# A change to a kernel

A Trainium2 kernel in raw Bass. Each change is traced through the code before it is run; then its result is given, and at the end why.

## The inputs

From the reference program:

~~~python
D_MODEL = 1024
BATCH = 1
SEQ = 512
DEPTH = 2
DEC_BATCH = 8
DEC_SEQ = 16
PAST_LEN = 256
CHUNK = 64
EPS = 1e-6
N_EVEN = (DEPTH + 1) // 2
N_ODD = DEPTH // 2
A_HEADS = 4
A_DK = 128
A_DV = 128
A_KW = A_HEADS * A_DK
A_VW = A_HEADS * A_DV
B_HEADS = 4
B_DK = 128
B_DV = 128
B_KW = B_HEADS * B_DK
B_VW = B_HEADS * B_DV
ROPE_BASE = 10000.0
IN0_WIDTH = 2 * A_KW + 2 * A_VW + 2 * B_KW + 2 * B_VW
MIX_WIDTH = A_VW + B_VW
C_HEADS = 4
C_INNER = 2 * D_MODEL
C_DH = C_INNER // C_HEADS
C_CONV = 4
C_BLOCK = 4
C_NBLK = C_INNER // C_BLOCK
D_FF = -(-8 * D_MODEL // (3 * 256)) * 256
kernel_name = 'hybrid_hgrn2_retnet_mlstm_stream_step'
_drawn_inputs = setup_inputs
def setup_inputs(seed: int = 0) -> dict:
    key = jax.random.key(seed)
    ks = iter(jax.random.split(key, 48))
    f32 = jnp.float32
    nrm = lambda shape, scale: scale * jax.random.normal(next(ks), shape, f32)
    gain = lambda shape: 1.0 + 0.05 * jax.random.normal(next(ks), shape, f32)
    return {
        'x_prompt': nrm((BATCH, SEQ, D_MODEL), 1.0),
        'x_sample': nrm((DEC_BATCH, DEC_SEQ, D_MODEL), 1.0),
        'state_hgrn': nrm((N_EVEN, DEC_BATCH, A_HEADS, A_DK, A_DV), 0.5),
        'state_ret': nrm((N_EVEN, DEC_BATCH, B_HEADS, B_DK, B_DV), 0.5),
        'state_mlstm_c': nrm((N_ODD, DEC_BATCH, C_HEADS, C_DH, C_DH), 0.1),
        'state_mlstm_n': nrm((N_ODD, DEC_BATCH, C_HEADS, C_DH), 0.1),
        'state_mlstm_m': nrm((N_ODD, DEC_BATCH, C_HEADS), 1.0),
        'state_conv': nrm((N_ODD, DEC_BATCH, C_CONV - 1, C_INNER), 1.0),
        'norm_mix': gain((DEPTH, D_MODEL)),
        'norm_ffn': gain((DEPTH, D_MODEL)),
        'norm_final': gain((D_MODEL,)),
        'w_in0': nrm((N_EVEN, D_MODEL, IN0_WIDTH), D_MODEL ** -0.5),
        'lb_logits': nrm((N_EVEN + 1, A_KW), 0.5),
        'hgrn_norm': gain((N_EVEN, A_DV)),
        'ret_norm': gain((N_EVEN, B_DV)),
        'w_out0': nrm((N_EVEN, MIX_WIDTH, D_MODEL), MIX_WIDTH ** -0.5),
        'w_up1': nrm((N_ODD, D_MODEL, 2 * C_INNER), D_MODEL ** -0.5),
        'conv_w': nrm((N_ODD, C_CONV, C_INNER), C_CONV ** -0.5),
        'conv_b': nrm((N_ODD, C_INNER), 0.02),
        'w_q1': nrm((N_ODD, C_NBLK, C_BLOCK, C_BLOCK), C_BLOCK ** -0.5),
        'w_k1': nrm((N_ODD, C_NBLK, C_BLOCK, C_BLOCK), C_BLOCK ** -0.5),
        'w_v1': nrm((N_ODD, C_NBLK, C_BLOCK, C_BLOCK), C_BLOCK ** -0.5),
        'w_ig': nrm((N_ODD, 3 * C_INNER, C_HEADS), (3 * C_INNER) ** -0.5),
        'b_ig': nrm((N_ODD, C_HEADS), 0.1),
        'w_fg': nrm((N_ODD, 3 * C_INNER, C_HEADS), (3 * C_INNER) ** -0.5),
        'b_fg': jnp.linspace(3.0, 6.0, C_HEADS, dtype=f32)[None, :] + nrm((N_ODD, C_HEADS), 0.1),
        'mlstm_norm': gain((N_ODD, C_DH)),
        'mlstm_skip': gain((N_ODD, C_INNER)),
        'w_down1': nrm((N_ODD, C_INNER, D_MODEL), C_INNER ** -0.5),
        'w_ffn_gate': nrm((DEPTH, D_MODEL, D_FF), D_MODEL ** -0.5),
        'w_ffn_up': nrm((DEPTH, D_MODEL, D_FF), D_MODEL ** -0.5),
        'w_ffn_down': nrm((DEPTH, D_FF, D_MODEL), D_FF ** -0.5),
    }
def setup_inputs(seed=0):
    import zlib
    import numpy as np
    out = dict(_drawn_inputs(seed))
    spreads = {}
    factors = {'mlstm_norm': 2.968, 'mlstm_skip': 4.634}
    for name, (base, spread) in spreads.items():
        noise = np.random.default_rng([zlib.crc32(name.encode()), seed]).standard_normal(out[name].shape)
        drawn = base * np.exp(spread * noise) if base else spread * noise
        out[name] = __import__('jax').numpy.asarray(drawn.astype(out[name].dtype))
    for name, factor in factors.items():
        out[name] = (out[name] * factor).astype(out[name].dtype)
    return out
~~~

## The kernel

This version passes the check below. Parts that the changes do not touch are left out, as marked.

~~~python
from contextlib import ExitStack
import concourse.bass as bass
from concourse import mybir
F32 = mybir.dt.float32
F32R = mybir.dt.float32r
U8 = mybir.dt.uint8
ACT = mybir.ActivationFunctionType
ALU = mybir.AluOpType
P = 128
D = 1024
SEQ, NB, TS = 512, 8, 16
NP = SEQ // P
# ... lines 13 to 28 left out
LEVELS = (1, 2, 4, 8, 16, 32, 64)
# ... lines 30 to 44 left out
CON = {}
_at = 0
for _name, _n in (("ones", 128), ("eps", 1), ("ident", 128), ("perm", 128), ("reset", T), ("ind", 8), ("tail", 8),
                  ("glast", 8), ("bd", 128), ("caus", 256), ("sel", 512)):
    CON[_name] = _at
    _at += _n
N_CON = _at
class Steps:
    def __init__(self, sem, names, base=0):
        self.sem, self.names, self.n, self.base = sem, {x: i + 1 for i, x in enumerate(names)}, len(names), base
    def at(self, name, r=0):
        return r * self.n + self.base + self.names[name]
    def rounds(self, r):
        return r * self.n + self.base
def trunk(nc, io):
    ctx = ExitStack()
    with ctx:
        sem = lambda name: ctx.enter_context(nc.semaphore(name))
        top = [16512]
        def sb(name, shape, dt=F32, at=None):
            n = mybir.dt.size(dt)
            for x in shape[1:]:
                n *= x
            n = (n + 31) // 32 * 32
            if at is None:
                off = top[0]
                top[0] += n
            else:
                off = at[0]
                at[0] += n
            assert top[0] <= 229312, (name, top[0])
            return nc.alloc_sbuf_tensor_at(name, shape, dt, offset=off)
# ... lines 77 to 88 left out
        con = sb("con", [P, N_CON])
        at_m = top[0]
        masks = sb("masks", [P, len(LEVELS), P], U8)
        eps = con[:, CON["eps"]:CON["eps"] + 1]
        ident = con[:, CON["ident"]:CON["ident"] + P]
        ones = con[:, CON["ones"]:CON["ones"] + P]
        perm = con[:, CON["perm"]:CON["perm"] + P]
        reset = con[:, CON["reset"]:CON["reset"] + T]
        at_r = top[0]
        a0, r0 = [at_a], [at_r]
# ... lines 99 to 101 left out
        ga = {x: sb(f"a_{x}", [P, T], at=a0) for x in ("f", "k", "b", "eb", "q", "kh", "att")}
# ... lines 103 to 108 left out
        bst = sb("bst", [P, P], at=a0)
        ast = sb("ast", [P, P], at=a0)
        mid = [sb(f"mid{t}", [P, P], at=a0) for t in range(NP - 1)]
        lbt = sb("lbt", [P, 5, H], at=a0)
        assert a0[0] <= at_a + 2 * 16 * T * 4, a0[0] - at_a
        gb = {x: sb(f"b_{x}", [P, T], at=r0) for x in ("q", "k", "t", "kt", "vt")}
        ga["kt"] = sb("a_kt", [P, T], at=r0)
        ga["vt"] = sb("a_vt", [P, T], at=r0)
# ... lines 117 to 122 stand in the diff
        nacc = sb("nacc", [P, T], at=n0)
        rstd = sb("rstd", [P, T], at=n0)
        ntmp = [sb(f"ntmp{s}", [P, T], at=n0) for s in range(4)]
        ffg = ntmp[0:2]
        ffs = [sb(f"ffs{s}", [P, T], at=n0) for s in range(2)]
        fft = [sb(f"fft{s}", [P, T], at=n0) for s in range(2)]
        yt = ntmp + ffs + fft
        psd = [ctx.enter_context(nc.psum_tensor(f"psd{s}", [P, 2, 512], F32)) for s in range(2)]
        psm = ctx.enter_context(nc.psum_tensor("psm", [P, 4, 512], F32))
# ... lines 132 to 147 left out
        def pe_dense(pe, n, g, hi, lo, k0=0, nk=8, first=True, last=True, ready=None, between=None,
# ... lines 149 to 155 left out
            for k in ks:
# ... lines 157 to 164 left out
                st, en = first and k == ks[0], last and not more and k == ks[-1]
                pe.matmul(o0, wh, x0, start=st, stop=False)
                pe.matmul(o1, wh, x1, start=st, stop=False)
# ... lines 168 to 177 left out
        class Norm:
# ... lines 179 to 217 left out
            def low_raw(self, v, k):
# ... lines 219 to 221 left out
                one = lambda x: x[:, bass.ds(k, 1), :].rearrange("p a c -> p (a c)")
                v.scalar_tensor_tensor(one(self.raw[1]), one(xT), par[:, bass.ds(self.gain + k, 1)],
# ... lines 224 to 227 left out
            def add(self, v, k, s):
# ... lines 229 to 232 left out
                v.tensor_tensor(nacc[:], nacc[:], sq[s][:], ALU.add).then_inc(self.acc_done, 1)
            def vec(self, v):
                if self.own_sum:
                    self.begin(v)
                    for k in range(KD):
                        self.add(v, k, k % 2)
# ... lines 239 to 302 left out
        raw3 = xh, xl
        norm3 = Norm("n3", PAR["ffn"] + 8, G_N3, U_FF1, lambda k: left(G_DN1 + k), raw=raw3)
        normf = Norm("nf", PAR["final"], G_NF, None, lambda k: left(G_NF - 8 + k), final=True)
        NL = len(LEVELS)
        z_done = Steps(sem("z_done"), ["aq", "af", "ai", "ag", "bq", "bk", "bv", "bg"])
        lv = [("p", l) for l in range(NL + 1)]
        aV = Steps(sem("aV"), ["f", "k", "b", "q", "dk0", "dk1", "kh"]
                   + [x for l in range(NL) for x in ((("d1", l), ("d0", l)))][:2] + [("cp", 0)]
                   + [x for l in range(NL) for x in (
# ... lines 312 to 322 stand in the diff
        b_out = sem("b_out")
        lb_done = sem("lb_done")
        lb_act = sem("lb_act")
        cp_turn = sem("cp_turn")
        bank = [psm[:, i, :] for i in range(4)]
        def tt(i):
            return slice(i * P, (i + 1) * P)
        def a_pe_level(pe, h, l):
            if l == 0:
# ... lines 332 to 340 left out
            for t in range(tiles):
                lhs = ga["k"][:, tt(t)] if l == 0 else qk[(l - 1) % 2][:, tt(t)]
                rhs = zq[:, tt(t)] if l == 0 else lhs
                o = b0[:, tt(t)] if t < NP else b1[:, 0:P]
                mm = pe.matmul(o, lhs, rhs, start=True, stop=True)
            mm.then_inc(aP.sem, 1)
        def pe_turn(pe, src, b0, b1, done):
            for t in range(NP + 1):
                o = b0[:, tt(t)] if t < NP else b1[:, 0:P]
                mm = pe.transpose(o, src[:, tt(t)], ident)
            mm.then_inc(done, 1)
        def pe_states(pe, h, g, PS, VS, kt_at, SS, att, q):
            pe.wait_ge(SS.sem, SS.at(kt_at, h))
            for t in range(NP):
                mm = pe.matmul(bank[2 + t % 2][:, tt(t // 2)], g["kt"][:, tt(t)], g["vt"][:, tt(t)], start=True,
                               stop=True)
            mm.then_inc(PS.sem, 1)
            for t in range(NP):
                pe.matmul(bank[0][:, tt(t)], g["vt"][:, tt(t)], att[:, tt(t)], start=(t == 0), stop=False,
                          skip_group_check=True)
            for t in range(1, NP):
                pe.wait_ge(VS.sem, VS.at(f"S{t - 1}", h))
                mm = pe.matmul(bank[0][:, tt(t)], mid[t - 1][:], q[:, tt(t)], start=False, stop=(t == NP - 1),
                               skip_group_check=True)
            mm.then_inc(PS.sem, 1)
        def pe_sample(pe, h, g, PS, VS, smp, s_in, att, q):
# ... lines 367 to 374 stand in the diff
                          skip_group_check=True)
            mm = pe.matmul(bank[1][:, 0:P], g["vt"][:, tt(NP)], att[:, tt(NP)], start=False, stop=True,
                           skip_group_check=True)
            mm.then_inc(PS.sem, 1)
        def pe_headnorm(pe, h, PS, SS, src):
            pe.wait_ge(SS.sem, SS.at("sq", h))
            pe.matmul(bank[2][:, 0:HT], ones, src[:, 0:HT], start=True, stop=True)
            pe.matmul(bank[3][:, 0:HT], ones, src[:, HT:T], start=True, stop=True).then_inc(PS.sem, 1)
        def a_pe_turns(pe, h):
            pe.wait_ge(aV.sem, aV.at(("cp", NL - 1), h))
            pe_turn(pe, zi, bank[0], bank[1], aP.sem)
            pe.wait_ge(aV.sem, aV.at(("cp", NL), h))
            pe_turn(pe, ga["kh"], bank[2], bank[3], aP.sem)
        def a_pe_head(pe, h):
            pe_states(pe, h, ga, aP, aV, "kt", aS, ga["att"], ga["q"])
        def a_pe_tail(pe, h):
            pe.wait_ge(aV.sem, aV.at("S3", h))
            pe_sample(pe, h, ga, aP, aV, asmp, a_in, ga["att"], ga["q"])
        def a_pe_norm(pe, h):
            pe_headnorm(pe, h, aP, aS, ga["kh"])
        def b_pe_rot(pe, h):
            pe.wait_ge(z_done.sem, z_done.at("bk", h))
            pe.matmul(bank[0][:, 0:HT], perm, zbq[:, 0:HT], start=True, stop=True)
            pe.matmul(bank[1][:, 0:HT], perm, zbq[:, HT:T], start=True, stop=True).then_inc(bP.sem, 1)
            pe.wait_ge(aS.sem, aS.at("lnr", h))
            pe.matmul(bank[2][:, 0:HT], perm, zbk[:, 0:HT], start=True, stop=True)
            pe.matmul(bank[3][:, 0:HT], perm, zbk[:, HT:T], start=True, stop=True).then_inc(bP.sem, 1)
        def b_pe_turns(pe, h):
            pe.wait_ge(z_done.sem, z_done.at("bv", h))
            pe.wait_ge(bV.sem, bV.at("sq", h))
            pe_turn(pe, zbv, bank[0], bank[1], bP.sem)
        def b_pe_turn_k(pe, h):
            pe.wait_ge(bV.sem, bV.at("k", h))
            pe_turn(pe, gb["k"], bank[2], bank[3], bP.sem)
        def b_pe_scores(pe, h):
            pe.wait_ge(bS.sem, bS.at("vt", h))
            for t in range(NP + 1):
                o = bank[0][:, tt(t)] if t < NP else bank[1][:, 0:P]
                mm = pe.matmul(o, gb["k"][:, tt(t)], gb["q"][:, tt(t)], start=True, stop=True)
            mm.then_inc(bP.sem, 1)
        def b_pe_states(pe, h):
            pe.wait_ge(bV.sem, bV.at("qh1", h))
            pe_states(pe, h, gb, bP, bV, "kt1", bS, gb["t"], gb["q"])
        def b_pe_tail(pe, h):
            pe.wait_ge(bV.sem, bV.at("S3", h))
            pe_sample(pe, h, gb, bP, bV, bsmp, b_in, gb["t"], gb["q"])
        def b_pe_norm(pe, h):
            pe_headnorm(pe, h, bP, bS, gb["k"])
# ... lines 423 to 426 left out
        def a_vec_gates(v, h):
            lbh, omh = lbt[:, 3, bass.ds(h, 1)], lbt[:, 4, bass.ds(h, 1)]
            v.wait_ge(z_done.sem, z_done.at("af", h))
            v.tensor_scalar(ga["f"][:], zf[:], omh, lbh, ALU.mult, ALU.add).then_inc(aV.sem, 1)
            v.wait_ge(aV.sem, aV.at("f", h))
            v.tensor_scalar(ga["k"][:], ga["f"][:], -1.0, 1.0, ALU.mult, ALU.add).then_inc(aV.sem, 1)
            v.wait_ge(aS.sem, aS.at("ln", h))
            v.tensor_tensor_scan(ga["b"][:], reset, ga["f"][:], 0.0, ALU.mult, ALU.add).then_inc(aV.sem, 1)
            v.wait_ge(aS.sem, aS.at("eb", h))
            v.tensor_tensor(ga["q"][:], zq[:], ga["eb"][:], ALU.mult).then_inc(aV.sem, 1)
            for lo, n, w in ((0, NP, P), (SEQ, NB, TS)):
                b = seqs(ga["b"], lo, n, w)
                v.tensor_tensor(seqs(ga["kh"], lo, n, w), b[:, :, w - 1:w].broadcast_to([P, n, w]), b,
# ... lines 440 to 444 left out
        def a_vec_diff(v, h, l):
# ... lines 446 to 449 left out
            mid = b[:, :, 0, m - 1:m].broadcast_to([P, n, m])
# ... lines 451 to 454 left out
        def a_vec_qk(v, h, l):
# ... lines 456 to 459 left out
            if l >= 2:
                v.wait_ge(aP.sem, aP.at(("p", l - 1), h))
            v.tensor_tensor(o[:, :, 1, :], four(zq)[:, :, 1, :], g[:, :, 1, :], ALU.mult).then_inc(aV.sem, 1)
            v.tensor_tensor(o[:, :, 0, :], four(ga["k"])[:, :, 0, :], g[:, :, 0, :], ALU.mult).then_inc(aV.sem, 1)
        def a_vec_take(v, h, l):
            b0, b1 = 2 * (l % 2), 2 * (l % 2) + 1
            att = ga["att"]
            v.wait_ge(aP.sem, aP.at(("p", l), h))
            if l == 0:
                v.tensor_tensor(seqs(att, 0, NP, P), bank[b0].rearrange("p (n w) -> p n w", w=P),
                                ident.unsqueeze(1).broadcast_to([P, NP, P]), ALU.mult)
                v.tensor_tensor(att[:, SEQ:T], bank[b1][:, 0:P], ident, ALU.mult).then_inc(aV.sem, 1)
# ... lines 472 to 475 left out
            if LEVELS[l - 1] < TS:
                v.copy_predicated(att[:, SEQ:T], mk, bank[b1][:, 0:P])
            v.copy_predicated(seqs(att, 0, NP, P), mk.unsqueeze(1).broadcast_to([P, NP, P]),
# ... lines 479 to 483 left out
        def a_vec_levels(v, h):
            a_vec_take(v, h, 1)
            for l in range(1, NL):
                a_vec_qk(v, h, l)
                if l + 1 < NL:
                    a_vec_diff(v, h, l + 1)
                a_vec_take(v, h, l + 1)
        def vec_prompt_states(v, h, PS, VS, S, out, decay):
            v.wait_ge(PS.sem, PS.at("st", h))
            for t in range(NP):
                src = bank[2 + t % 2][:, tt(t // 2)]
                if t == 0:
                    v.tensor_copy(mid[0][:], src).then_inc(VS.sem, 1)
                    continue
                v.wait_ge(VS.sem, VS.at(f"S{t - 1}", h))
                if t == NP - 1 and (not isinstance(h, int) or h):
                    v.wait_ge(out, 16 * (2 * h))
# ... lines 501 to 510 stand in the diff
            vec_mask_v(v, h, ga, aV, aS)
            if beside is not None:
                beside()
            v.wait_ge(aP.sem, aP.at("oS", h))
            dec = seqs(ga["eb"], SEQ, NB, TS)[:, :, TS - 1:TS].broadcast_to([P, NB, P])
# ... lines 516 to 523 stand in the diff
            v.wait_ge(aV.sem, aV.at("u1", h))
            v.tensor_scalar(mix[:, bass.ds(h, 1), :].rearrange("p a c -> p (a c)"), ga["att"][:],
                            par[:, PAR["hgrn"]:PAR["hgrn"] + 1], None, ALU.mult).then_inc(aV.sem, 1)
            v.wait_ge(aS.sem, aS.at("r", h))
            v.wait_ge(aV.sem, aV.at("mixg", h))
            m = mix[:, bass.ds(h, 1), :].rearrange("p a c -> p (a c)")
            v.tensor_tensor(m, m, ga["kh"][:], ALU.mult).then_inc(aV.sem, 1)
        def b_vec_rot(v, h):
            for z, o, b0, st in ((zbq, gb["q"], 0, ("tq", "sq", "pq")), (zbk, gb["k"], 2, ("tk", "sk", "pk"))):
# ... lines 533 to 535 left out
                v.wait_ge(bP.sem, bP.at(st[2], h))
                v.tensor_tensor(two(gb["t"][:]), psm[:, b0:b0 + 2, 0:HT], two(sin[:]), ALU.mult).then_inc(bV.sem, 1)
                v.wait_ge(bV.sem, bV.at(st[1], h))
                v.tensor_tensor(o[:], o[:], gb["t"][:], ALU.add).then_inc(bV.sem, 1)
                v.wait_ge(bV.sem, bV.at("q" if b0 == 0 else "k", h))
        def b_vec_scores(v, h):
            v.wait_ge(bP.sem, bP.at("att", h))
            v.wait_ge(b_in, 16 * 3 * (h + 1))
            v.tensor_tensor(seqs(gb["t"], 0, NP, P), bank[0].rearrange("p (n w) -> p n w", w=P),
                            dret[:, 0:1, :].broadcast_to([P, NP, P]), ALU.mult).then_inc(bV.sem, 1)
            v.tensor_tensor(gb["t"][:, SEQ:T], bank[1][:, 0:P], dret[:, 1, :], ALU.mult).then_inc(bV.sem, 1)
            v.tensor_tensor(seqs(gb["q"], 0, NP, P), seqs(gb["q"], 0, NP, P),
                            win[:, 0:1, :].broadcast_to([P, NP, P]), ALU.mult).then_inc(bV.sem, 1)
            v.tensor_tensor(gb["q"][:, SEQ:T], gb["q"][:, SEQ:T], win[:, 1, :], ALU.mult).then_inc(bV.sem, 1)
        def b_vec_states(v, h):
            vec_prompt_states(v, h, bP, bV, bst, b_out,
                              lambda t: con[:, bass.ds(CON["glast"] + 2 * h, 1)])
# ... lines 553 to 560 stand in the diff
        def b_vec_mix(v, h):
            v.wait_ge(bS.sem, bS.at("sq", h))
            v.wait_ge(z_done.sem, z_done.at("bg", h))
            v.scalar_tensor_tensor(gb["t"][:], gb["t"][:], par[:, PAR["ret"]:PAR["ret"] + 1], zbg[:], ALU.mult,
                                   ALU.mult).then_inc(bV.sem, 1)
            v.wait_ge(bV.sem, bV.at("mixn", h))
            v.wait_ge(bS.sem, bS.at("r", h))
            v.tensor_tensor(mix[:, bass.ds(h + 4, 1), :].rearrange("p a c -> p (a c)"), gb["t"][:], gb["k"][:],
                            ALU.mult).then_inc(bV.sem, 1)
        def in0_evac(a, h, j):
# ... lines 571 to 574 left out
            if again:
                user = {"aq": (aV, ("qk1", NL - 1)), "af": (aV, "f"), "ai": (aP, "vt"), "ag": (aV, "u1"),
                        "bq": (bV, "k"), "bk": (bV, "k"), "bv": (bP, "vt"), "bg": (bV, "mixg")}[name]
                a.wait_ge(user[0].sem, user[0].at(user[1], h - 1))
                if name == "bk":
                    a.wait_ge(bP.sem, bP.at("pk", h - 1))
                if name == "bq":
                    a.wait_ge(bP.sem, bP.at("pq", h - 1))
                if name == "aq":
                    a.wait_ge(aP.sem, aP.at(("p", 0), h - 1))
# ... lines 585 to 603 left out
        def act_turned(a, h, dst, b0, PS, SS, name, scales=(1.0, 1.0), steps=1):
            a.wait_ge(PS.sem, PS.at(name, h))
# ... lines 606 to 609 left out
        def a_act_turns(a, h):
            act_turned(a, h, ga["vt"], 0, aP, aS, "vt")
            act_turned(a, h, ga["kt"], 2, aP, aS, "kt")
        def act_headnorm(a, h, PS, VS, SS, src, buf):
            a.wait_ge(VS.sem, VS.at("u1", h))
            a.activation(buf[:], src[:], ACT.Square).then_inc(SS.sem, 1)
            ln_exp_set(a)
            a.wait_ge(PS.sem, PS.at("n", h))
# ... lines 618 to 620 left out
        def a_act_norm(a, h):
            act_headnorm(a, h, aP, aV, aS, ga["att"], ga["kh"])
        def b_act_turns(a, h):
            act_turned(a, h, gb["vt"], 0, bP, bS, "vt")
            tail = lambda i: con[:, bass.ds(CON["tail"] + 2 * h + i, 1)]
            act_turned(a, h, gb["kt"], 2, bP, bS, "kt", (tail(0), tail(1)), 2)
        def b_act_norm(a, h):
            act_headnorm(a, h, bP, bV, bS, gb["t"], gb["k"])
# ... lines 629 to 689 left out
        NOFF = NP * (NP - 1) // 2
        att = sb("att", [P, T + NOFF * P], at=r3)
# ... lines 692 to 709 left out
        class MLstm:
            def __init__(self):
# ... lines 712 to 721 left out
                self.gP = Steps(sem("m_gP"), ["gate", "sel", "a"])
                self.gS = Steps(sem("m_gS"), ["pre", "abs", "exp", "ln", "E", "W", "a"])
                self.gV = Steps(sem("m_gV"), ["f", "i", "lf", "b", "i2", "l2", "lm", "ix", "lx", "m", "M", "a",
                                              "w0", "w1", "w2", "mo0", "mo1", "cpo", "cso"])
                kts, units = range(KH), range(NB)
                self.P = Steps(sem("m_P"), [(x, k) for k in kts for x in ("qk", "v", "tk")]
# ... lines 728 to 732 left out
                self.V = Steps(sem("m_V"), [(x, k) for k in kts for x in ("v", "x")]
                               + [("qh", 0), ("qh", 1)] + [("ex", t) for t in tiles5]
                               + [("qh", 2), "wl0", "wl1", "att", ("qh", 3), "dec0", "dec1", "w2", "w3", "w4"]
# ... lines 736 to 739 left out
                self.S = Steps(sem("m_S"), [(x, k) for k in kts for x in ("k", "x", "q", "tk")]
# ... lines 741 to 743 left out
                self.G = Steps(sem("m_G"), [("h", k) for k in range(1, KH)] + [("s", k) for k in range(1, KH)] + ["sD"])
                self.PT = Steps(sem("m_PT"), ["tok", "sumS", "varS"])
                self.VT = Steps(sem("m_VT"), [("ln", k) for k in kts] + [("sk", 0), ("sk", 1), "xcS", ("sk", 2), ("sk", 3)]
                                + [("lnS", k) for k in kts] + [("skS", k) for k in kts])
                self.ST = Steps(sem("m_ST"), ["numS", "sqS", "lnvS", "rsS"] + [("hi", k) for k in kts] + ["hiS"])
                self.GT = Steps(sem("m_GT"), [("z", k) for k in kts] + [("lo", k) for k in kts] + ["zS", "loS"])
                self.B = sem("m_B")
                self.X = sem("m_X")
# ... lines 752 to 762 left out
            def evac_x(self, a, i, s):
                g = G_UP1 + Z_RAW + s
                a.wait_ge(pe_unit, U_UP1 + Z_RAW + 2 * i + s + 1)
                dst = xp[:, bass.ds(2 * i + s, 1), :].rearrange("p a c -> p (a c)")
# ... lines 767 to 808 left out
            def act(self, a):
# ... lines 810 to 862 left out
                a.activation(t1[:], t1[:], ACT.Ln, bias=con[0:H, CON["ones"]:CON["ones"] + 1]).then_inc(S_.sem, 1)
# ... lines 864 to 902 left out
                link(v.tensor_reduce(odd[:], con[:, CON["ind"]:CON["ind"] + NB].rearrange("p (j o) -> p o j", o=2),
                                     mybir.AxisListType.X, ALU.add))
# ... lines 905 to 907 left out
                link(v.tensor_copy(n_smp[:, 1:1 + NB], con[:, CON["ind"]:CON["ind"] + NB]))
# ... lines 909 to 918 left out
            def vec(self, v):
# ... lines 920 to 944 left out
                st = lambda r: r[:, SEQ:T].rearrange("p (b c) -> p b c", c=TS)
# ... lines 946 to 949 left out
                v.tensor_scalar(fgr[:], pM[0][0:H, 0:T], gsm[:, 1:2], None, ALU.add).then_inc(V_.sem, 1)
                v.tensor_scalar(igr[:], pM[1][0:H, 0:T], gsm[:, 0:1], None, ALU.add).then_inc(V_.sem, 1)
# ... lines 952 to 954 left out
                v.tensor_tensor_scan(bro[:], reset[0:H, :], fgr[:], 0.0, ALU.mult, ALU.add).then_inc(V_.sem, 1)
                v.tensor_copy(i2[:], igr[:]).then_inc(V_.sem, 1)
                v.tensor_copy(l2[:], fgr[:]).then_inc(V_.sem, 1)
                v.tensor_tensor(mo[:, 0:NB].unsqueeze(2), first(fgr), m0, ALU.add).then_inc(V_.sem, 1)
                v.wait_ge(V_.sem, V_.at("lm"))
                v.tensor_tensor(first(i2), first(i2), mo[:, 0:NB].unsqueeze(2), ALU.max).then_inc(V_.sem, 1)
                v.memset(first(l2), NEVER).then_inc(V_.sem, 1)
                v.wait_ge(V_.sem, V_.at("lx"))
                v.tensor_tensor_scan(mro[:], l2[:], i2[:], 0.0, ALU.add, ALU.max).then_inc(V_.sem, 1)
# ... lines 964 to 972 left out
                v.tensor_tensor(st(rowW), st(rowM), m0.broadcast_to([H, NB, TS]), ALU.add).then_inc(V_.sem, 1)
                v.tensor_copy(mo[:, 0:1], mro[:, SEQ - 1:SEQ]).then_inc(V_.sem, 1)
                v.tensor_copy(mo[:, 1:1 + NB].unsqueeze(2), st(mro)[:, :, TS - 1:TS]).then_inc(V_.sem, 1)
# ... lines 976 to 1051 left out
            def pe_tokens(self, pe, h, k, between=None):
# ... lines 1053 to 1059 left out
                if k == 0:
                    pe.wait_ge(self.X, h + 1)
# ... lines 1062 to 1070 left out
                pe.transpose(bank[3][:, tt(0)], kT[:, k, tt(NP)], ident).then_inc(P_.sem, 1)
# ... lines 1072 to 1082 left out
            def pe_tail_var(self, pe, h):
# ... lines 1084 to 1086 left out
                pe.matmul(bank[2][:, P:2 * P], ones, att[:, SEQ:T], start=False, stop=True).then_inc(self.PT.sem, 1)
# ... lines 1088 to 1109 left out
            def pe_head(self, pe, h):
# ... lines 1111 to 1144 left out
                for f in range(KH):
                    for c in range(NP):
                        pe.matmul(U[f][:, tt(c)], vtok[:, c, tt(f)], att[:, tt(c)], start=(c == 0), stop=(c == 0),
                                  skip_group_check=True)
# ... lines 1149 to 1157 left out
                for c in range(NP - 1):
                    mm = pe.matmul(B[0][:, P * (c + 1):SEQ], ones, part[c], start=False, stop=(c == NP - 2),
                                   skip_group_check=True)
# ... lines 1161 to 1179 left out
            def pe_normalisers(self, pe, h):
                P_, V_, S_ = self.P, self.V, self.S
                for c in range(NP):
                    mm = pe.matmul(bank[1][GW * c:GW * (c + 1), :], n_one, ktok[:, c, :], start=True, stop=c > 0,
                                   skip_group_check=True)
# ... lines 1185 to 1206 left out
            def blocks(self, pool, h, k):
# ... lines 1208 to 1210 left out
                for j in range(3):
                    w = wqkv[:, j, KH * h + k:KH * h + k + 1, :]
                    pool.tensor_tensor(blk[k % 2][:, j, :].rearrange("p (b o) -> p b o", o=4),
                                       con[:, CON["bd"]:CON["bd"] + P].rearrange("p (b o) -> p b o", o=4),
                                       w.broadcast_to([P, P // 4, 4]), ALU.mult).then_inc(self.B, 1)
            def vec_head(self, v, h):
                P_, V_, S_, T_ = self.P, self.V, self.S, self.VT
                for k in range(KH):
                    v.wait_ge(P_.sem, P_.at(("v", k), h))
                    v.tensor_copy(vtok[:, 0:NP, tt(k)], B[2].rearrange("p (t c) -> p t c", c=P)).then_inc(V_.sem, 1)
# ... lines 1221 to 1241 left out
                v.tensor_copy(wl[:, 0:NP].unsqueeze(2), seqs(att, 0, NP, P)[:, :, P - 1:P]).then_inc(V_.sem, 1)
# ... lines 1243 to 1246 left out
                v.tensor_tensor(att[:, 0:T], att[:, 0:T], pD[0][:, 0:T], ALU.mult).then_inc(V_.sem, 1)
# ... lines 1248 to 1265 left out
                for u in range(NB):
                    self.vec_beside(v, h, u)
                    o, k = self.unit(u)
                    for j in range(KH):
                        v.wait_ge(P_.sem, P_.at(("su", u, j), h))
                        C, b = Cs[HOME[h][u]][:, j, :], NP + 2 * j + o
                        v.scalar_tensor_tensor(C, C, dec[:, b:b + 1], U[j], ALU.mult, ALU.add).then_inc(V_.sem, 1)
            def vec_beside(self, v, h, u):
                P_, V_, S_ = self.P, self.V, self.S
                ns = nS[:, h, :, :]
                if u == 0:
                    v.tensor_tensor(rt[:].rearrange("p k (b c) -> p k b c", c=TS),
                                    qT[:, :, SEQ:T].rearrange("p k (b c) -> p k b c", c=TS),
                                    ns.unsqueeze(3).broadcast_to([P, KH, NB, TS]), ALU.mult).then_inc(V_.sem, 1)
# ... lines 1280 to 1282 left out
                elif u == 1:
                    v.wait_ge(S_.sem, S_.at("dnS", h))
                    both = bank[0][:, P:P + NW * KH].rearrange("p (k b) -> p k b", b=NW)
                    v.tensor_copy(nP[:, h, :].unsqueeze(2), both[:, :, 0:1]).then_inc(V_.sem, 1)
# ... lines 1287 to 1292 left out
                elif u == 3:
                    v.wait_ge(P_.sem, P_.at("sum", h))
                    for k in range(KH):
                        hk = hb[:, KH * h + k, 0:SEQ]
                        v.scalar_tensor_tensor(hk, B[0], -1.0 / DH, hk, ALU.mult, ALU.add).then_inc(V_.sem, 1)
# ... lines 1298 to 1303 left out
            def vec_skip(self, v, h, ks):
                for k in ks:
                    ft = KH * h + k
                    v.wait_ge(self.VT.sem, self.VT.at(("ln", k), h))
                    v.scalar_tensor_tensor(xc[:, ft, 0:SEQ], xc[:, ft, 0:SEQ], par[:, PAR["skip"] + ft:PAR["skip"] + ft + 1],
                                           hb[:, ft, 0:SEQ], ALU.mult, ALU.add).then_inc(self.VT.sem, 1)
            def vec_center_s(self, v, h):
                hs = hb[:, KH * h:KH * (h + 1), SEQ:T]
                v.wait_ge(self.PT.sem, self.PT.at("sumS", h))
                v.scalar_tensor_tensor(hs, bank[2][:, 0:P].unsqueeze(1).broadcast_to([P, KH, P]), -1.0 / DH, hs, ALU.mult,
                                       ALU.add).then_inc(self.VT.sem, 1)
            def vec_skip_s(self, v, h):
# ... lines 1316 to 1320 left out
                for k in range(KH):
                    ft = KH * h + k
                    v.wait_ge(self.VT.sem, self.VT.at(("lnS", k), h))
                    v.scalar_tensor_tensor(xc[:, ft, SEQ:T], xc[:, ft, SEQ:T], par[:, PAR["skip"] + ft:PAR["skip"] + ft + 1],
                                           hb[:, ft, SEQ:T], ALU.mult, ALU.add).then_inc(self.VT.sem, 1)
# ... lines 1326 to 1340 left out
            def act_streams(self, a, h):
                x = xp[:, KH * h:KH * (h + 1), NCONV - 1 + SEQ:XW].rearrange("p k (b c) -> p k b c", c=XS)
                a.activation(xs[:].rearrange("p k (b c) -> p k b c", c=TS), x[:, :, :, NCONV - 1:XS], ACT.Copy)\
                    .then_inc(self.X, 1)
            def act_head(self, a, h):
# ... lines 1346 to 1366 left out
                a.activation(att[:, 0:T], att[:, 0:T], ACT.Exp).then_inc(S_.sem, 1)
# ... lines 1368 to 1387 left out
                a.activation(att[:, 0:SEQ], B[0], ACT.Abs).then_inc(S_.sem, 1)
# ... lines 1389 to 1395 left out
                a.activation(att[:, SEQ:T], bank[0][:, 0:P], ACT.Abs).then_inc(S_.sem, 1)
# ... lines 1397 to 1402 left out
                for c0, c1 in ((0, SEQ), (SEQ, T)):
                    a.activation(att[:, c0:c1], att[:, c0:c1], ACT.Square, scale=DSCALE).then_inc(S_.sem, 1)
# ... lines 1405 to 1416 left out
                a.wait_ge(P_.sem, P_.at("R", h))
# ... lines 1418 to 1452 left out
            def pool_head(self, pool, h):
# ... lines 1454 to 1477 left out
                for k in range(1, KH):
# ... lines 1479 to 1481 left out
                    pool.tensor_tensor(one, one, kT[:, k, 0:SEQ], ALU.add).then_inc(G_.sem, 1)
                pool.wait_ge(G_.sem, G_.at(("s", KH - 1), h))
                pool.wait_ge(S_.sem, S_.at("D", h))
                pool.tensor_tensor(one, one, att[:, 0:SEQ], ALU.add).then_inc(G_.sem, 1)
# ... lines 1486 to 1605 left out
        def vec_residual(v, units, g0, norm=None):
            if norm is not None:
                norm.begin(v)
            def tile(i, s):
                v.wait_ge(pe_unit, units[0] + units[1] * (2 * i + s + 1))
                x = xT[:, bass.ds(2 * i + s, 1), :].rearrange("p a (c d) -> p (a c) d", c=2)
                v.tensor_tensor(x, x, psd[(g0 + s) % 2][:, :, 0:HT], ALU.add).then_inc(evac[(g0 + s) % 2], 1)
# ... lines 1613 to 1627 left out
        class FeedForward:
# ... lines 1629 to 1638 left out
            def act(self, a):
                for f, before, u, g in self.parts():
                    with a.Fori(0, f // 2) as i:
                        for s in range(2):
# ... lines 1643 to 1648 left out
                            a.activation(self.h[0][:, bass.ds(2 * i + s, 1), :].rearrange("p a c -> p (a c)"), fft[s][:],
                                         ACT.Copy).then_inc(self.hi, 1)
            def vec(self, v):
                v.wait_ge(self.norm.std_done, 2)
                for f, before, u, g in self.parts():
                    with v.Fori(0, f // 2) as i:
                        for s in range(2):
# ... lines 1656 to 1666 left out
                            one = lambda x: x[:, bass.ds(2 * i + s, 1), :].rearrange("p a c -> p (a c)")
# ... lines 1668 to 1686 left out
        def _(sp):
# ... lines 1688 to 1690 left out
            first = CON["ident"]
            sp.dma_start(con[:, 0:first], io["con"][:, 0:first]).then_inc(con_in, 16)
# ... lines 1693 to 1697 left out
            sp.dma_start(con[:, first:], io["con"][:, first:]).then_inc(con_all, 16)
            def stream(u0, u1, shift=0):
                with sp.Fori(u0 // 2, u1 // 2) as i:
                    for s in range(2):
                        sp.wait_ge(w_split, 2 * i + s - 1)
                        sp.dma_start(wraw[s][:], io["w"][bass.ds(2 * i + s + shift, 1)].rearrange("a p k c -> p (a k) c"))\
# ... lines 1704 to 1741 left out
        def _(a):
            def load_head(h):
# ... lines 1744 to 1746 left out
                a.dma_start(asmp[:], io["st_hgrn"][bass.ds(h, 1)].rearrange("a p b v -> p (a b) v")).then_inc(a_in, 16)
                a.dma_start(bsmp[:], io["st_ret"][bass.ds(h, 1)].rearrange("a p b v -> p (a b) v")).then_inc(b_in, 16)
                a.dma_start(dret[:], io["dret"][bass.ds(h, 1)].rearrange("a p b v -> p (a b) v")).then_inc(b_in, 16)
                a.dma_start(win[:], io["win"][bass.ds(h, 1)].rearrange("a p b v -> p (a b) v")).then_inc(b_in, 16)
            def store_a(h):
                a.wait_ge(aV.sem, aV.at("Sa1", h))
                a.dma_start(io["hgrn_p"][bass.ds(h, 1)].rearrange("a p v -> p (a v)"), ast[:]).then_inc(a_out, 16)
                a.dma_start(io["hgrn_s"][bass.ds(h, 1)].rearrange("a p b v -> p (a b) v"), asmp[:]).then_inc(a_out, 16)
            def store_b(h):
                a.wait_ge(bV.sem, bV.at("Sa1", h))
                a.dma_start(io["ret_p"][bass.ds(h, 1)].rearrange("a p v -> p (a v)"), bst[:]).then_inc(b_out, 16)
                a.dma_start(io["ret_s"][bass.ds(h, 1)].rearrange("a p b v -> p (a b) v"), bsmp[:]).then_inc(b_out, 16)
            a.wait_ge(con_in, 16 * 2)
            norm0.act(a)
            for r in range(2):
                a.wait_ge(lb_done, 2)
# ... lines 1763 to 1765 left out
            a.dma_start(vmask[:, 0:NL, :], io["masks"]).then_inc(tab_in, 16)
# ... lines 1767 to 1826 left out
        def _(v):
# ... lines 1828 to 1830 left out
            v.tensor_tensor(lbt[:, 0, :], lg[:, 0, :], lg[:, 1, :], ALU.max).then_inc(lb_done, 1)
            v.wait_ge(lb_done, 1)
            v.tensor_tensor(lbt[:, 1:3, :], lg, lbt[:, 0:1, :].broadcast_to([P, 2, H]), ALU.subtract)\
                .then_inc(lb_done, 1)
            v.wait_ge(lb_act, 2)
            v.tensor_tensor(lbt[:, 0, :], lbt[:, 1, :], lbt[:, 2, :], ALU.add).then_inc(lb_done, 1)
            v.wait_ge(lb_done, 3)
            v.reciprocal(lbt[:, 0, :], lbt[:, 0, :]).then_inc(lb_done, 1)
            v.wait_ge(lb_done, 4)
            v.tensor_tensor(lbt[:, 3, :], lbt[:, 1, :], lbt[:, 0, :], ALU.mult).then_inc(lb_done, 1)
            v.wait_ge(lb_done, 5)
            v.tensor_scalar(lbt[:, 4, :], lbt[:, 3, :], -1.0, 1.0, ALU.mult, ALU.add).then_inc(lb_done, 1)
            v.wait_ge(lb_done, 6)
# ... lines 1844 to 1850 stand in the diff
                    b_vec_rot(v, h - 1)
                    b_vec_scores(v, h - 1)
                    b_vec_states(v, h - 1)
                    vec_mask_v(v, h - 1, gb, bV, bS)
                a_vec_gates(v, h)
                a_vec_diff(v, h, 0)
                if prev:
                    b_vec_tail(v, h - 1)
                a_vec_first_level(v, h)
# ... lines 1860 to 1887 left out
            for k in range(KD):
# ... lines 1889 to 1891 left out
                v.tensor_tensor(x, x, psd[(G_DN1 + k) % 2][:, :, 0:HT], ALU.add).then_inc(evac[(G_DN1 + k) % 2], 1)
                norm3.low_raw(v, k)
                norm3.add(v, k, k % 2)
# ... lines 1895 to 1984 left out
def _constants():
    import numpy as np
    f = np.float32
    con = np.zeros((P, N_CON), f)
    con[:, CON["ident"]:CON["ident"] + P] = np.eye(P)
    con[:, CON["ones"]:CON["ones"] + P] = 1
# ... lines 1991 to 1995 left out
    con[:, CON["perm"]:CON["perm"] + P] = perm
# ... lines 1997 to 1999 left out
    con[:, CON["reset"]:CON["reset"] + T] = ~start
    con[:, CON["ind"]:CON["ind"] + NB] = np.arange(P)[:, None] // TS == np.arange(NB)
    lg = np.log1p(-np.exp2(-5.0 - np.arange(H)))
    i = np.arange(P)
    for h in range(H):
        con[:, CON["tail"] + 2 * h] = np.exp(lg[h] * (P - 1 - i))
        con[:, CON["tail"] + 2 * h + 1] = np.exp(lg[h] * (TS - 1 - i % TS))
        con[:, CON["glast"] + 2 * h] = np.exp(lg[h] * P)
        con[:, CON["glast"] + 2 * h + 1] = np.exp(lg[h] * TS)
    con[:, CON["eps"]] = EPS
    con[:, CON["bd"]:CON["bd"] + P] = i[:, None] // 4 == i // 4
    s, j = i[:, None], i[None, :]
    same = s // TS == j // TS
    con[:, CON["caus"]:CON["caus"] + P] = np.where(s <= j, 0, NEVER)
    con[:, CON["caus"] + P:CON["caus"] + 2 * P] = np.where((s <= j) & same, 0, NEVER)
    for h in range(H):
        con[h, CON["sel"] + h * P:CON["sel"] + (h + 1) * P] = 1
# ... lines 2017 to 2030 left out
    return {"con": con, "masks": masks, "dret": dret, "win": win, "cos": np.cos(ang).astype(f),
# ... lines 2032 to 2034 left out
    def tiles(w, order=None):
# ... lines 2036 to 2048 left out
        out, at = [], 0
# ... lines 2050 to 2073 left out
    more = {"wgx": wgx, "wqkv": wqkv, "gsm": gsm, "st_n": st_n, "st_c": st_c, "conv": conv}
# ... lines 2075 to 2103 left out
~~~

## The check

Each version is built for the chip and then run in the instruction-level simulator with its race detector on. The run must end, and the outputs must be finite and agree with the reference within bounds. A version can fail by a data race, a semaphore race, a deadlock, NaN or inf, wrong values, a read of memory that it has not written, or a refusal by the build. The simulator fills memory that was never written with NaN and refuses most reads of bytes that still belong to an earlier tile.

## Change 1, to the kernel above

~~~diff
--- before.py
+++ after.py
@@ -117,6 +117,8 @@
         asmp = sb("asmp", [P, NB, P], at=r0)
         bsmp = sb("bsmp", [P, NB, P], at=r0)
         vmask = sb("vmask", [P, NB, P], at=r0)
+        vpar = vmask[:, 0:2, :]
+        even = sb("even", [P, 2], at=r0)
         assert r0[0] <= 229312, r0[0]
         n0 = [at_r]
         sq = [sb(f"sq{s}", [P, T], at=n0) for s in range(2)]
@@ -312,11 +314,11 @@
                        [("qk1", l), ("qk0", l)] + ([("d1", l + 1), ("d0", l + 1)] if l + 1 < NL else []) + [("cp", l + 1)])]
                    + ["S0", "S1", "S2", "S3", "vm", "Sd", "Sa0", "Sa1", "u0", "u1", "mixg", "mixn"])
         aS = Steps(sem("aS"), ["ln", "eb", "ek"] + [("g", l) for l in range(NL)] + ["vt", "kt", "sq", "lnr", "r"])
-        aP = Steps(sem("aP"), [("p", l) for l in range(NL + 1)] + ["vt", "kt", "st", "o", "s0", "s1", "oS", "n"])
+        aP = Steps(sem("aP"), [("p", l) for l in range(NL + 1)] + ["vt", "kt", "st", "o", "s0", "s1", "s2", "s3", "oS", "n"])
         bV = Steps(sem("bV"), ["tq", "sq", "q", "tk", "sk", "k", "d0", "d1", "qh0", "qh1",
                    "S0", "S1", "S2", "S3", "vm", "Sa0", "Sa1", "u0", "u1", "mixn", "mixg"])
         bS = Steps(sem("bS"), ["vt", "kt0", "kt1", "sq", "lnr", "r"])
-        bP = Steps(sem("bP"), ["pq", "pk", "vt", "kt", "att", "st", "o", "s0", "s1", "oS", "n"])
+        bP = Steps(sem("bP"), ["pq", "pk", "vt", "kt", "att", "st", "o", "s0", "s1", "s2", "s3", "oS", "n"])
         a_in = sem("a_in")
         b_in = sem("b_in")
         a_out = sem("a_out")
@@ -367,8 +369,13 @@
             pe.wait_ge(s_in, 16 * (h + 1))
             pe.wait_ge(VS.sem, VS.at("vm", h))
             for r in range(2):
-                pe.matmul(bank[2 + r], g["kt"][:, tt(NP)], vmask[:, 4 * r:4 * r + 4, :].rearrange("p b v -> p (b v)"),
-                          start=True, stop=True).then_inc(PS.sem, 1)
+                if r:
+                    pe.wait_ge(PS.sem, PS.at("s1", h))
+                for j in (2 * r, 2 * r + 1):
+                    own = slice(32 * j, 32 * (j + 1))
+                    pe.matmul(bank[2 + j % 2][:, 2 * P * r:2 * P * (r + 1)], g["kt"][own, tt(NP)],
+                              vpar[own].rearrange("p o v -> p (o v)"), start=True, stop=True,
+                              skip_group_check=True).then_inc(PS.sem, 1)
             for b in range(NB):
                 c = b * TS
                 pe.matmul(bank[1][:, c:c + TS], smp[:, b, :], q[:, SEQ + c:SEQ + c + TS], start=(b == 0), stop=False,
@@ -501,10 +508,11 @@
                 dst = mid[t] if t < NP - 1 else S
                 v.scalar_tensor_tensor(dst[:], mid[t - 1][:], decay(t), src, ALU.mult, ALU.add).then_inc(VS.sem, 1)
         def vec_mask_v(v, h, g, VS, SS):
-            ind = con[:, CON["ind"]:CON["ind"] + NB]
             v.wait_ge(SS.sem, SS.at("vt", h))
-            v.tensor_tensor(vmask[:], g["vt"][:, tt(NP)].unsqueeze(1).broadcast_to([P, NB, P]),
-                            ind.unsqueeze(2).broadcast_to([P, NB, P]), ALU.mult).then_inc(VS.sem, 1)
+            v.tensor_tensor(vpar, g["vt"][:, tt(NP)].unsqueeze(1).broadcast_to([P, 2, P]),
+                            even[:].unsqueeze(2).broadcast_to([P, 2, P]), ALU.mult).then_inc(VS.sem, 1)
+        def of_bank(smp, r):
+            return smp[:].rearrange("p (g r o) v -> p r g (o v)", g=2, r=2)[:, r]
         def a_vec_states(v, h):
             vec_prompt_states(v, h, aP, aV, ast, a_out, lambda t: ga["eb"][:, t * P + P - 1:t * P + P])
         def a_vec_tail(v, h, beside=None):
@@ -516,8 +524,8 @@
             v.tensor_tensor(asmp[:], asmp[:], dec, ALU.mult).then_inc(aV.sem, 1)
             v.wait_ge(aV.sem, aV.at("Sd", h))
             for r in range(2):
-                s = asmp[:, 4 * r:4 * r + 4, :].rearrange("p b v -> p (b v)")
-                v.tensor_tensor(s, s, bank[2 + r], ALU.add).then_inc(aV.sem, 1)
+                s = of_bank(asmp, r)
+                v.tensor_tensor(s, s, bank[2 + r].rearrange("p (g c) -> p g c", g=2), ALU.add).then_inc(aV.sem, 1)
             v.wait_ge(z_done.sem, z_done.at("ag", h))
             v.tensor_tensor(ga["att"][:, 0:SEQ], bank[0], zg[:, 0:SEQ], ALU.mult).then_inc(aV.sem, 1)
             v.tensor_tensor(ga["att"][:, SEQ:T], bank[1][:, 0:P], zg[:, SEQ:T], ALU.mult).then_inc(aV.sem, 1)
@@ -553,8 +561,9 @@
         def b_vec_tail(v, h):
             v.wait_ge(bP.sem, bP.at("oS", h))
             for r in range(2):
-                s = bsmp[:, 4 * r:4 * r + 4, :].rearrange("p b v -> p (b v)")
-                v.scalar_tensor_tensor(s, s, con[:, bass.ds(CON["glast"] + 2 * h + 1, 1)], bank[2 + r], ALU.mult,
+                s = of_bank(bsmp, r)
+                v.scalar_tensor_tensor(s, s, con[:, bass.ds(CON["glast"] + 2 * h + 1, 1)],
+                                       bank[2 + r].rearrange("p (g c) -> p g c", g=2), ALU.mult,
                                        ALU.add).then_inc(bV.sem, 1)
             v.tensor_copy(gb["t"][:, 0:SEQ], bank[0]).then_inc(bV.sem, 1)
             v.tensor_copy(gb["t"][:, SEQ:T], bank[1][:, 0:P]).then_inc(bV.sem, 1)
@@ -1844,7 +1853,9 @@
             v.wait_ge(con_all, 16)
             v.wait_ge(tab_in, 16 * 3)
             v.tensor_copy(masks[:], vmask[:, 0:NL, :]).then_inc(lb_done, 1)
-            v.wait_ge(lb_done, 7)
+            v.tensor_reduce(even[:], con[:, CON["ind"]:CON["ind"] + NB].rearrange("p (j o) -> p o j", o=2),
+                            mybir.AxisListType.X, ALU.add).then_inc(lb_done, 1)
+            v.wait_ge(lb_done, 8)
             def head(h, prev):
                 if prev:
                     a_vec_tail(v, h - 1)
~~~

### Trace

1. The hunks in order.
 - Allocation: `vpar` is a view of the first two slots of `vmask`. `even` is [P, 2] F32, 32 bytes after `vmask` in the `r0` region.
 - `aP` and `bP` gain the names `s2` and `s3` between `s1` and `oS`.
 - `pe_sample`: two K=128, N=512 matmuls become four K=32, N=256 matmuls into banks 2 and 3, with a wait on `s1` in the middle.
 - `vec_mask_v`: writes 2 slots instead of 8 and reads `even` instead of `ind`. `of_bank` is new.
 - `a_vec_tail` and `b_vec_tail`: each adds a bank to a strided set of four sample states.
 - Vector preamble: a `tensor_reduce` into `even`, with `lb_done` now awaited at 8.

2. Who writes `even` before its first read? `tensor_reduce(even[:], con[... "ind" ...].rearrange("p (j o) -> p o j", o=2), X, ADD)` reads `con` after `v.wait_ge(con_all, 16)`. `ind` lies after `ident`, so the DMA of `con[:, first:]` carries it. The reduce gives even[p, o] = sum over j of ind[p, 2j+o]. `ind` is `p // TS == b`. Token 5 is batch 0, giving (1, 0). Token 20 is batch 1, giving (0, 1). Token 127 is batch 7, giving (0, 1). The operands are F32 in SBUF, and the reduction runs along the free axis.

3. `lb_done`: the six earlier steps reach 6, the masks copy makes 7 and the reduce makes 8. `v.wait_ge(lb_done, 8)` therefore covers both before `head`. The other printed waits are at 6 or below and are `>=` waits, and every printed increment comes from Vector. The masks copy reads `vmask[:, 0:NL, :]`, and the first write of `vpar` follows the wait on 8.

4. Do the bytes of `even` survive all heads? The printed `r0` tiles are seven of 2560 bytes and three of 4096, or 30208. The `n0` tiles are twelve of 2560, or 30720. On the printed lines `even` would lie under the last `fft` tile; lines 99 to 101 could shift this. `fft` is first used by `FeedForward`, whose input needs `mix` of every head. `b_vec_mix` of the last head follows the last `vec_mask_v` on Vector, so that reuse comes later. The growth is 32 bytes and the total under `assert r0[0] <= 229312` cannot be formed.

5. Values in `vpar`: `vt[:, tt(NP)]` is broadcast to [P, 2, P] and multiplied by `even[:].unsqueeze(2)` broadcast to [P, 2, P]. All operands start at partition 0, so no inputs differ in quadrant. `vpar[token, o]` is the value row when the batch parity is o, else 0. The wait on `vt` stands before it, and `even` was ordered by step 3.

6. The matmuls by hand.
 - r=0, j=0: tokens 0:32 (batches 0 and 1) go to bank 2, columns 0:256. Slot o=0 sums tokens 0:16 and slot o=1 sums tokens 16:32.
 - j=1: tokens 32:64 (batches 2 and 3) go to bank 3, columns 0:256.
 - r=1, j=2: tokens 64:96 (batches 4 and 5) go to bank 2, columns 256:512.
 - j=3: tokens 96:128 (batches 6 and 7) go to bank 3, columns 256:512.
 Both operands start at partition 32j. The output spans partitions 0:128 and stays inside one 2 KiB bank.

7. Is a 32-row operand at partition 96 legal? The Trainium skill (TensorE: Matmul & The Clock Gate) allows tile rows at 0/32/64/96 as long as they match the operands' start partitions, and times four K=32 row tiles. The operands match here. Any further restriction in the builder is not visible.

8. Do different row tiles meet in one bank? The Trainium skill (PSUM — Partial Sum Buffer) says that two row tiles writing one bank at once collide and that software must separate them. j=0 and j=1 use banks 2 and 3. Before j=2, `pe.wait_ge(PS.sem, PS.at("s1", h))` stands. `s0` and `s1` are both completion increments on the matmuls, and the total at `s1` needs both of them. Thus j=2 enters bank 2 after j=0, and j=3 enters bank 3 after j=1. The full-array matmuls after j=3 write bank 1 only.

9. Full-array work before j=0: the `st` matmuls wrote banks 2 and 3. Both tails wait `VS.at("S3", h)`, and Vector reaches S3 only after it waits on `st` and reads those banks. The next full-array writes there, in `pe_headnorm`, wait on `sq`. `sq` follows `u1`, which follows `oS` and both state adds. So banks 2 and 3 are clean at both ends.

10. Written bits: j=2 has `start=True` and clears the bits of bank 2 over all quadrants, including columns 0:256. Only bits are cleared and the data stays. No later matmul accumulates into columns 0:256, and a Vector read does not depend on the bit. In j=2 and j=3 every output column is overwritten, so j=0's and j=1's sums remain intact.

11. Counts: per head `aP` has 8 levels, then vt, kt, st, o, s0, s1, s2, s3, oS, n, or 18. The loop increments four times, in the order s0 to s3, after `o` and before `oS`. At h=0 the `aP` wait on `s1` is for 14 and j=1 brings 14; at h=3 it is 68 and 68. For `bP` there are 13 names, `s1` is 9, and at h=3 it is 48. All printed readers use `.at`, so the shift follows. The PE waits on an increment that its own already issued matmul delivers, and nothing later is required, so there is no cycle.

12. `of_bank`: `"p (g r o) v -> p r g (o v)"` with g=2, r=2 gives b = 4g + 2r + o. r=0 selects batches 0, 1, 4, 5 and r=1 selects 2, 3, 6, 7. The bank viewed as `"p (g c) -> p g c"` has g=0 in columns 0:256 and g=1 in 256:512. This agrees with step 6 on both banks. Both shapes are [P, 2, 256], the partition dimension is untouched, and each instruction has one PSUM tensor input. The two in-place updates touch disjoint states. For stream a, `Sd` is awaited before them.

13. Does a mask write overtake a matmul that reads `vpar`? After the mask for stream a, Vector waits for `aP` `oS` in `a_vec_tail` before stream b's mask. Stream b's tail waits for `bP` `oS` before the next a mask in the printed `head` order. PE matmuls complete in program order, so `oS` covers s0 to s3. PE reads `vpar` after `VS.at("vm", h)`.

14. Weighing: no fault follows from the printed lines. The riskiest access is j=2 and j=3 re-entering banks 2 and 3 from other row tiles, closed by the `s1` wait. The batch permutation is closed by `of_bank`. What remains is the unseen bytes behind `even` and the builder's view of a row tile at 96. The forecast is a pass.

Verdict before the run: it passes the check (chance of passing: 85 in 100).

### Result

The version passed the check.

## Why change 1 passed

A near version failed with a data race:

~~~text
PsumBankConflict: PSUM bank conflict (core 0): PE WRITE(psm) and the earlier PE WRITE(psm) both use PSUM bank 6, partitions 0-31, and nothing orders them: the earlier instruction is PE instruction #471 and engine PE is only synchronized with PE instructions through #439. PSUM collision: two Tensor Engine matmuls from different row tiles (stationary operands at SBUF partitions 0 and 64, tiling mode 32x128) write the same PSUM bank quadrant (partitions 0-127 and 0-127) without ordering. The PE array runs different row tiles of one tiling mode concurrently; on trn2 this is NRT error 1004 (PSUM_COLLISION) at 4 or more fp32 columns per matmul and silently wrong sums at 1-2 columns.
[cut]
~~~

From that version to this one:

~~~diff
--- before.py
+++ after.py
@@ -315,9 +315,9 @@
                    + ["S0", "S1", "S2", "S3", "vm", "Sd", "Sa0", "Sa1", "u0", "u1", "mixg", "mixn"])
         aS = Steps(sem("aS"), ["ln", "eb", "ek"] + [("g", l) for l in range(NL)] + ["vt", "kt", "sq", "lnr", "r"])
-        aP = Steps(sem("aP"), [("p", l) for l in range(NL + 1)] + ["vt", "kt", "st", "o", "s0", "s1", "oS", "n"])
+        aP = Steps(sem("aP"), [("p", l) for l in range(NL + 1)] + ["vt", "kt", "st", "o", "s0", "s1", "s2", "s3", "oS", "n"])
         bV = Steps(sem("bV"), ["tq", "sq", "q", "tk", "sk", "k", "d0", "d1", "qh0", "qh1",
                    "S0", "S1", "S2", "S3", "vm", "Sa0", "Sa1", "u0", "u1", "mixn", "mixg"])
         bS = Steps(sem("bS"), ["vt", "kt0", "kt1", "sq", "lnr", "r"])
-        bP = Steps(sem("bP"), ["pq", "pk", "vt", "kt", "att", "st", "o", "s0", "s1", "oS", "n"])
+        bP = Steps(sem("bP"), ["pq", "pk", "vt", "kt", "att", "st", "o", "s0", "s1", "s2", "s3", "oS", "n"])
         a_in = sem("a_in")
         b_in = sem("b_in")
@@ -370,10 +370,11 @@
             pe.wait_ge(VS.sem, VS.at("vm", h))
             for r in range(2):
+                if r:
+                    pe.wait_ge(PS.sem, PS.at("s1", h))
                 for j in (2 * r, 2 * r + 1):
-                    rows_ = slice(32 * j, 32 * (j + 1))
-                    mm = pe.matmul(bank[2 + j % 2][:, 2 * P * (j // 2):2 * P * (j // 2 + 1)], g["kt"][rows_, tt(NP)],
-                                   vpar[rows_].rearrange("p o v -> p (o v)"), start=True, stop=True,
-                                   skip_group_check=True)
-                mm.then_inc(PS.sem, 1)
+                    own = slice(32 * j, 32 * (j + 1))
+                    pe.matmul(bank[2 + j % 2][:, 2 * P * r:2 * P * (r + 1)], g["kt"][own, tt(NP)],
+                              vpar[own].rearrange("p o v -> p (o v)"), start=True, stop=True,
+                              skip_group_check=True).then_inc(PS.sem, 1)
             for b in range(NB):
                 c = b * TS
~~~

The riskiest point is the reuse of two banks by different row tiles. Slices j=0 and j=2 both write `bank[2]`; j=1 and j=3 both write `bank[3]`. Their operands start at partitions 0, 64, 32 and 96, so all four are different row tiles of the PE array. Disjoint columns do not help, because the PSUM page says different row tiles may not access one bank at the same time and leaves the ordering to software.

Two things keep it right. Each matmul carries its own `.then_inc(PS.sem, 1)`, and `pe.wait_ge(PS.sem, PS.at("s1", h))` stands before j=2. At h=0 stream a waits for 14, which needs the completion of both j=0 and j=1. The added names `s2` and `s3` keep later counts true.

The near version issued all four with only `mm.then_inc(PS.sem, 1)` after each pair and no wait between them. Its message names exactly that: two PE writes to `psm`, bank 6, stationary operands at partitions 0 and 64, with PE synchronized only through #439 while the earlier write is #471. `psd` is allocated first and fills four banks, so bank 6 is `bank[2]`, and the pair is j=0 and j=2. The rule is stated by both the skill page and the message.

The values hold because the matmuls put batches 0, 1, 4, 5 in `bank[2]` and 2, 3, 6, 7 in `bank[3]`, and `of_bank` selects the sample states in the same order.

The trace in hindsight. The forecast was right. Step 8 decided it, naming the `s1` wait as what separates j=0 from j=2 and j=1 from j=3; the near version's run confirms that hazard. Recounted: 18 names in `aP`, 13 in `bP`, waits of 14, 68 and 48, and 30208 against 30720 bytes all hold.

Step 4 rested on left-out allocation lines, and step 9's "next full-array writes there" rested on the left-out PE call order. The pass settles both for the simulator. It also settles step 7's doubt about a row tile at partition 96: the build accepted it. Chip execution of this version is not run.

To carry over. When a full-height matmul is split into row slices at different start partitions, check every pair that writes one PSUM bank quadrant for a wait that covers the earlier one's completion, or an explicit drain, even if the columns are disjoint. Then recount the semaphore names and the order in which the banks now hold the results.
